# A change to a kernel

A Trainium2 kernel in Tile. Each change is traced through the code before it is run; then its result is given, and at the end why.

## The inputs

From the reference program:

~~~python
D_MODEL = 1024
BATCH = 1
SEQ = 2048
DEPTH = 2
D_MIX = D_MODEL
GLA_HEADS = 4
GLA_DK = 64
GLA_DV = 128
GLA_WIDTH = GLA_HEADS * GLA_DV
GLA_KEY_WIDTH = GLA_HEADS * GLA_DK
GLA_GATE_RANK = 16
GLA_GATE_TEMP = 16.0
GLA_CHUNK = 64
MLA_HEADS = 4
MLA_NOPE = 128
MLA_ROPE = 64
MLA_QK = MLA_NOPE + MLA_ROPE
MLA_DV = 128
MLA_WIDTH = MLA_HEADS * MLA_DV
MLA_Q_RANK = 256
MLA_KV_RANK = 128
ROPE_THETA = 10000.0
Q_BLOCK = 128
EPS = 1e-6
IN_SPLITS = (GLA_KEY_WIDTH, GLA_KEY_WIDTH, GLA_WIDTH, GLA_GATE_RANK, GLA_WIDTH,
             MLA_Q_RANK, MLA_KV_RANK, MLA_ROPE, MLA_WIDTH)
D_IN = sum(IN_SPLITS)
kernel_name = "hymba_gla_mla_hybrid_trunk"
_drawn_inputs = setup_inputs
def setup_inputs(seed: int = 0) -> dict:
    key = jax.random.key(seed)
    ks = jax.random.split(key, 16)
    f32 = jnp.float32
    def w(k, shape, fan_in):
        return jax.random.normal(k, shape, f32) * (fan_in ** -0.5)
    def gain(k, shape):
        return 1.0 + 0.02 * jax.random.normal(k, shape, f32)
    x = jax.random.normal(ks[0], (BATCH, SEQ, D_MODEL), f32)
    offsets = jax.random.randint(ks[1], (BATCH, 1), 0, 1024, dtype=jnp.int32)
    positions = offsets + jnp.arange(SEQ, dtype=jnp.int32)[None, :]
    return {
        "x": x,
        "positions": positions,
        "norm_g": gain(ks[2], (DEPTH, D_MODEL)),
        "w_in": w(ks[3], (DEPTH, D_MODEL, D_IN), D_MODEL),
        "w_gla_gate_up": w(ks[4], (DEPTH, GLA_GATE_RANK, GLA_KEY_WIDTH), GLA_GATE_RANK),
        "b_gla_gate": 0.01 * jax.random.normal(ks[5], (DEPTH, GLA_KEY_WIDTH), f32),
        "gla_norm_g": gain(ks[6], (DEPTH, GLA_DV)),
        "mla_q_norm_g": gain(ks[7], (DEPTH, MLA_Q_RANK)),
        "w_uq": w(ks[8], (DEPTH, MLA_Q_RANK, MLA_HEADS * MLA_QK), MLA_Q_RANK),
        "mla_kv_norm_g": gain(ks[9], (DEPTH, MLA_KV_RANK)),
        "w_ukv": w(ks[10], (DEPTH, MLA_KV_RANK, MLA_HEADS * (MLA_NOPE + MLA_DV)), MLA_KV_RANK),
        "q_head_g": gain(ks[11], (DEPTH, MLA_QK)),
        "k_head_g": gain(ks[12], (DEPTH, MLA_QK)),
        "w_out": w(ks[13], (DEPTH, D_MIX, D_MODEL), D_MIX),
    }
def setup_inputs(seed=0):
    import zlib
    import numpy as np
    out = dict(_drawn_inputs(seed))
    spreads = {}
    factors = {'b_gla_gate': 8.0,
     'gla_norm_g': 4.583,
     'mla_q_norm_g': 8.0,
     'mla_kv_norm_g': 8.0,
     'q_head_g': 8.0,
     'k_head_g': 8.0}
    for name, (base, spread) in spreads.items():
        noise = np.random.default_rng([zlib.crc32(name.encode()), seed]).standard_normal(out[name].shape)
        drawn = base * np.exp(spread * noise) if base else spread * noise
        out[name] = __import__('jax').numpy.asarray(drawn.astype(out[name].dtype))
    for name, factor in factors.items():
        out[name] = (out[name] * factor).astype(out[name].dtype)
    return out
~~~

## The kernel

This version passes the check below. Parts that the changes do not touch are left out, as marked.

~~~python
import math
from contextlib import ExitStack
import numpy as np
import concourse.bass as bass
import concourse.tile as tile
from concourse import mybir
from concourse._compat import with_exitstack
F32 = mybir.dt.float32
F32R = mybir.dt.float32r
I32 = mybir.dt.int32
AF = mybir.ActivationFunctionType
ALU = mybir.AluOpType
AX = mybir.AxisListType
PSUM = bass.MemoryType.PSUM
DRAM = bass.MemoryType.DRAM
P = 128
S = 2048
D = 1024
NT = S // P
KT = D // P
DEPTH = 2
HEADS = 4
EPS = 1e-6
# ... lines 24 to 26 left out
QD = 512
NQD = S // QD
NTP = 3
NQ = 4
NSTG = 3
NYC = 10
QPOS = [(0, 3), (1, 1), (1, 3), (2, 1), (2, 3), (3, 0)] + [(p, b) for p in range(3, 7) for b in (1, 3)] + [(7, 0), (7, 1)]
PRE = (2, 4, 5, 6)
PACE = [(-1.0, 0.151, 5.4, 2.1, 2, 10),
        (-0.6, 0.162, 1.8, 6.2, 3, 8)]
PEO = {mybir.EngineType.PE}
BOOT = {mybir.EngineType.PE, mybir.EngineType.Activation, mybir.EngineType.DVE}
# ... lines 39 to 46 stand in the diff
        nc.sync.dma_start(out=o, in_=i)
    cp = ctx.enter_context(tc.tile_pool(name="cp", bufs=1))
    lp = ctx.enter_context(tc.tile_pool(name="lp", bufs=2))
    up = ctx.enter_context(tc.tile_pool(name="up", bufs=NUNITS))
    hp = ctx.enter_context(tc.tile_pool(name="hp", bufs=2))
    dp = ctx.enter_context(tc.tile_pool(name="dp", bufs=1, space=DRAM))
    cst = cp.tile([P, C_KEPT], F32, name="cst")
    ident = cst[:, C_ID:C_ID + P]
    mask = cst[:, C_MASK:C_MASK + P]
    gmask = cst[:, C_GM:C_GM + P]
    tri_r = cp.tile([P, P], F32R, name="tri_r")
    ind = cst[:, C_IND:C_IND + 2]
    ones = cp.tile([P, 2], F32, name="ones")
# ... lines 60 to 65 left out
    x0 = xT.rearrange("(k p) s -> p k s", p=P)
    xd = [dp.tile([P, 4, KT, P], F32, name=f"xd{q}") for q in range(NQD)]
    sd = [dp.tile([P, QD], F32, name=f"sd{q}") for q in range(NQD)]
    gd = [dp.tile([P, 512], F32, name=f"gd{t}") for t in range(NT)]
    yd = [dp.tile([P, KT, QD], F32, name=f"yd{q}") for q in range(NQD)]
    qd = [dp.tile([P, HEADS, 2, 192], F32, name=f"qd{g}") for g in range(NG)]
    def unit(shape, dt, name):
        return up.tile(shape, dt, tag="u", name=name)
    def tr(o, i):
        k = i.shape[0]
        T.transpose(o, i, ident[:k, :k])
    def mm3(o, lh, ll, rh, rl, start, stop):
        T.matmul(o, lhsT=lh, rhs=rh, start=start, stop=False)
        T.matmul(o, lhsT=lh, rhs=rl, start=False, stop=False)
        T.matmul(o, lhsT=ll, rhs=rh, start=False, stop=stop)
    def rsq(pool, v, n, y, tag, bufs=2):
        l = pool.tile([P, n], F32, tag=tag + "l", name="rl", bufs=bufs)
        A.activation(out=l, in_=v, func=AF.Ln)
        y0 = pool.tile([P, n], F32, tag=tag + "y", name="ry", bufs=bufs)
        A.activation(out=y0, in_=l, func=AF.Exp, scale=-0.5)
        q = pool.tile([P, n], F32, tag=tag + "q", name="rq", bufs=bufs)
        V.tensor_tensor(out=q, in0=y0, in1=y0, op=ALU.mult)
        V.tensor_tensor(out=q, in0=q, in1=v, op=ALU.mult)
        V.tensor_scalar(out=q, in0=q, scalar1=-0.5, scalar2=1.5, op0=ALU.mult, op1=ALU.add)
        V.tensor_tensor(out=y, in0=y0, in1=q, op=ALU.mult)
    def addeps(v):
        V.tensor_scalar(out=v, in0=v, scalar1=EPS, scalar2=None, op0=ALU.add)
    def logsig(pool, z, n, tag, bufs=2, a=None):
        if a is None:
            a = pool.tile([P, n], F32, tag=tag, name="ls_a", bufs=bufs)
        A.activation(out=a, in_=z, func=AF.Abs)
        A.activation(out=a, in_=a, func=AF.Exp, scale=-1.0)
        A.activation(out=a, in_=a, func=AF.Ln, bias=1.0)
        V.scalar_tensor_tensor(out=a, in0=z, scalar=0.0, in1=a, op0=ALU.min, op1=ALU.subtract)
        return a
    def silu(pool, z, tag, a=None, r=None, m=None):
        if r is None:
            a = logsig(pool, z, 512, tag, a=a)
            A.activation(out=a, in_=a, func=AF.Exp)
# ... lines 105 to 117 stand in the diff
    tc.keep_in_program_order(A.preload_act_table_set("natural_log_exp_and_others"))
    pos_i = sin.rearrange("p t c -> p (t c)")[0:NT, 0:P].bitcast(I32)
    pos_f = cos.rearrange("p t c -> p (t c)")[0:NT, 0:P]
    def rotary(pool, ps):
        tr(ps[:, 0:NT], pos_f)
        pos = pool.tile([P, NT], F32, name="pos", bufs=1)
        V.tensor_copy(pos, ps[:, 0:NT])
        ang = pool.tile([P, NT, 32], F32, tag="osn", name="ang")
        V.tensor_tensor(out=ang, in0=pos.unsqueeze(2).broadcast_to([P, NT, 32]),
                        in1=cst[:, C_IF:C_IF + 32].unsqueeze(1).broadcast_to([P, NT, 32]), op=ALU.mult)
        kk = pool.tile([P, NT, 32], F32, tag="osn", name="kk")
        magic = 1.5 * 2.0 ** 23
        V.tensor_scalar(out=kk, in0=ang, scalar1=float(np.float32(1.0 / (2 * math.pi))), scalar2=magic,
                        op0=ALU.mult, op1=ALU.add)
        V.tensor_scalar(out=kk, in0=kk, scalar1=-magic, scalar2=None, op0=ALU.add)
        rest = 2 * math.pi
        for i in range(5):
# ... lines 135 to 137 left out
            else:
                c = float(np.float32(rest))
            V.scalar_tensor_tensor(out=ang, in0=kk, scalar=-c, in1=ang, op0=ALU.mult, op1=ALU.add)
            rest -= c
        lim = 3.1415925
        V.tensor_scalar(out=ang, in0=ang, scalar1=lim, scalar2=-lim, op0=ALU.min, op1=ALU.max)
        V.tensor_scalar(out=kk, in0=ang, scalar1=-1.0, scalar2=None, op0=ALU.mult)
        V.tensor_tensor(out=kk, in0=ang, in1=kk, op=ALU.max)
        V.tensor_scalar(out=kk, in0=kk, scalar1=-1.0, scalar2=math.pi / 2, op0=ALU.mult, op1=ALU.add)
        A.activation(out=cos, in_=kk, func=AF.Sin)
        tc.keep_in_program_order(A.activation(out=sin, in_=ang, func=AF.Sin))
        tc.keep_in_program_order(A.preload_act_table_set("natural_log_exp_and_others"))
        V.tensor_scalar(out=nsin, in0=sin, scalar1=-1.0, scalar2=None, op0=ALU.mult)
    def rope(eng, pool, o, i, n, c, s, ns, tag, u=None):
        if u is None:
            u = pool.tile([P, n, 64], F32, tag=tag, name="ropeu", bufs=1)
        c2 = c.unsqueeze(2).broadcast_to([P, n, 2, 32])
        eng.tensor_tensor(out=u.rearrange("p n (a b) -> p n a b", a=2),
                          in0=i.rearrange("p n (a b) -> p n a b", a=2), in1=c2, op=ALU.mult)
        w = pool.tile([P, n, 64], F32, tag=tag + "w", name="ropew", bufs=1)
        eng.tensor_tensor(out=w[:, :, 0:32], in0=i[:, :, 32:64], in1=ns, op=ALU.mult)
# ... lines 159 to 190 stand in the diff
            tc.keep_in_program_order(A.activation(out=w, in_=w3, func=AF.Copy))
            tc.keep_in_program_order(V.tensor_tensor(out=w[64:96, :], in0=w3[64:96, :], in1=w[64:96, :].bitcast(F32),
                                                     op=ALU.subtract))
        r["finish_w3"] = finish_w3
        def finish():
            sc = 192.0 ** -0.5
            tc.keep_in_program_order(V.tensor_tensor(out=r["gqk"], in0=qk2[:, 0:1], in1=qk2[:, 1:2], op=ALU.mult))
            tc.keep_in_program_order(V.tensor_scalar(out=r["gqk"], in0=r["gqk"], scalar1=sc, scalar2=None, op0=ALU.mult))
            tc.keep_in_program_order(V.tensor_scalar(out=r["gqr"], in0=r["gqr"], scalar1=sc, scalar2=None, op0=ALU.mult))
        r["finish"] = finish
    def wchunk(stage, kk, src, cols, n, name, scale, lo=None, us=None, halves=(0, 1)):
        us, pieces = wpieces(stage, kk, src, cols, n, name, scale, lo, us, halves)
        for load, split in pieces:
            load()
            split()
        return us
    def wpieces(stage, kk, src, cols, n, name, scale, lo=None, us=None, halves=(0, 1)):
# ... lines 208 to 211 left out
        def load(half, k0):
            if k0 == 0:
                for part in "hl":
                    us[part, half] = unit([P, 4, n], F32R, f"{name}_{part}{half}")
            st = sts[half, k0] = stage(half, k0)
            r0 = half * 512 + k0 * P
            if laid:
                dma(st, src[:, half * 4 + k0:half * 4 + k0 + kk, :])
                return
            for c, c_src, w in cols:
                dma(st[:, :, c:c + w], src[r0:r0 + kk * P, c_src:c_src + w].rearrange("(k p) c -> p k c", p=P))
        def split(half, k0):
            st = sts.pop((half, k0))
            hi, ll = us["h", half][:, k0:k0 + kk, :], us["l", half][:, k0:k0 + kk, :]
            if scale[0] == "rows":
                for k in range(kk):
                    g = scale[1][:, half * 4 + k0 + k:half * 4 + k0 + k + 1]
                    if lo is G and k % 2 == 1:
                        G.tensor_scalar(out=st[:, k, :], in0=st[:, k, :], scalar1=g, scalar2=None, op0=ALU.mult)
                        A.activation(out=hi[:, k, :], in_=st[:, k, :], func=AF.Copy)
                        G.tensor_tensor(out=ll[:, k, :], in0=st[:, k, :], in1=hi[:, k, :].bitcast(F32),
                                        op=ALU.subtract)
                        continue
                    A.activation(out=hi[:, k, :], in_=st[:, k, :], func=AF.Copy, scale=g)
                    V.scalar_tensor_tensor(out=ll[:, k, :], in0=st[:, k, :], scalar=g,
                                           in1=hi[:, k, :].bitcast(F32), op0=ALU.mult, op1=ALU.subtract)
            elif half == 0 and lo is V:
                A.activation(out=hi, in_=st, func=AF.Copy, scale=scale[1])
                V.scalar_tensor_tensor(out=ll, in0=st, scalar=scale[1], in1=hi.bitcast(F32),
                                       op0=ALU.mult, op1=ALU.subtract)
            else:
                if half == 0:
                    A.activation(out=st, in_=st, func=AF.Copy, scale=scale[1])
                A.activation(out=hi, in_=st, func=AF.Copy)
                lo.tensor_tensor(out=ll, in0=st, in1=hi.bitcast(F32), op=ALU.subtract)
        keys = [(half, k0) for half in halves for k0 in range(0, 4, kk)]
        return us, [(lambda i=i: load(*i), lambda i=i: split(*i)) for i in keys]
    def split_small(stage, src, n, g, hi, lo):
        sv = stage()[:, 0:n]
        dma(sv, src)
        A.activation(out=hi, in_=sv, func=AF.Copy, scale=g)
        V.scalar_tensor_tensor(out=lo, in0=sv, scalar=g, in1=hi.bitcast(F32), op0=ALU.mult, op1=ALU.subtract)
    def wk(us, k, n):
        return us["h", k // 4][:, k % 4, 0:n], us["l", k // 4][:, k % 4, 0:n]
    smalls = [{} for _ in range(DEPTH)]
    wi, wo = {}, {}
    COLS = {"mi": (w_mi, 464), "qk": (w_qk, 512), "v": (w_v, 512), "gt": (w_gt, 512), "mg": (w_mg, 512)}
    def pool_stage(pool, kk, tag="stg", bufs=3):
        return lambda n: (lambda half, k0: pool.tile([P, kk, 512], F32, tag=tag, name="stg", bufs=bufs)[:, :, 0:n])
    def wi_pieces(l, which, stage, kk=2, lo=None):
        src, n = COLS[which]
        wi[which], pieces = wpieces(stage, kk, src[l], None, n, f"w{which}{l}", ("rows", smalls[l]["g8"]),
                                    lo)
        return pieces
    def load_wi(l, which, wp):
        for load, split in wi_pieces(l, which, pool_stage(wp, 2)(COLS[which][1])):
            load()
# ... lines 269 to 276 left out
    def block(o, hT, us, n, ins=None):
        for k in range(KT):
            wh, wl = wk(us, k, n)
            mm3(o[:, 0:n], hT[:, 0, k, :], hT[:, 1, k, :], wh, wl, k == 0, k == KT - 1)
            for f in (ins or {}).get(k, ()):
                f()
    def open_work(st, l):
        wp = st.enter_context(tc.tile_pool(name=f"wp{l}", bufs=2, reuse_waits="tile"))
        pp = st.enter_context(tc.tile_pool(name=f"pp{l}", bufs=1, space=PSUM, reuse_waits="tile"))
        return wp, pp
    def acc(pp, name):
        return pp.tile([P, 512], F32, tag="acc", name=name, bufs=4)
    def gps(pp, shape, name):
        return pp.tile(shape, F32, tag="g", name=name, bufs=3)
    def x_tile(wp, name):
        return wp.tile([P, D], F32, tag="x", name=name, bufs=3)
    def hT_tile(name):
        return hp.tile([P, 2, KT, P], F32R, tag="hT", name=name)
    def x_src(l, t):
        return xt[t] if l == 0 else xd[t // 4][:, t % 4]
    def split_x(xs, hT, half, lo=None):
        ks = slice(half * 4, half * 4 + 4)
# ... lines 299 to 311 stand in the diff
    def pass1(l, wp, pp, w1, lat, hT01):
        sm = smalls[l]
        lr = w1.tile([P, 2, 3, 32], F32R, name="lr", bufs=1)
        Z = w1.tile([P, 2, 256], F32, name="Z", bufs=1)
        V.memset(lr.bitcast(F32), 0.0)
        V.memset(lr[:, :, 0:3:2, 16:17].bitcast(F32), 1.0)
        V.memset(Z, 0.0)
        lrTs, las, gts, lns, ops, qks, vps, glas = ({} for _ in range(8))
        xs, sss, hTs = {}, {}, dict(hT01)
        def prep_x(t):
            xs[t] = x_tile(wp, "xt")
            for ks in ((slice(0, 512), slice(512, 1024)) if l == 0 and t == 0 else (slice(0, D),)):
                dma(xs[t][:, ks], x_src(l, t).rearrange("p k c -> p (k c)")[:, ks])
        def prep_h(t, half):
# ... lines 326 to 345 stand in the diff
            V.tensor_scalar(out=lt[:, 0:3:2, 0:16], in0=mi[:, 448:464].unsqueeze(1).broadcast_to([P, 2, 16]),
                            scalar1=r, scalar2=None, op0=ALU.mult)
            V.scalar_tensor_tensor(out=lt[:, 1, 0:16], in0=mi[:, 448:464], scalar=r, in1=lt[:, 0, 0:16].bitcast(F32),
                                   op0=ALU.mult, op1=ALU.subtract)
            v = v3[:, t, :]
            jk = w1.tile([P, 256], F32, tag="jk", name="jk", bufs=1)
            A.activation(out=jk, in_=mi[:, 0:256], func=AF.Square, scale=1.0 / 16.0, accum_out=v[:, 0:1])
            A.activation(out=jk[:, 0:128], in_=mi[:, 256:384], func=AF.Square, scale=128.0 ** -0.5,
                         accum_out=v[:, 1:2])
            A.activation(out=jk[:, 128:192], in_=mi[:, 384:448], func=AF.Square, scale=192.0 ** -0.5,
                         accum_out=v[:, 2:3])
            V.tensor_scalar(out=v, in0=v, scalar1=rt[:, t, 2:3], scalar2=EPS, op0=ALU.mult, op1=ALU.add)
            r2 = w1.tile([P, 2], F32, name="r2")
            rsq(w1, v[:, 0:2], 2, r2, "lr2")
            V.tensor_scalar(out=r2, in0=r2, scalar1=r, scalar2=None, op0=ALU.mult)
            ln = w1.tile([P, 512], F32, tag="vs", name="ln")
            V.tensor_scalar(out=ln[:, 0:256], in0=mi[:, 0:256], scalar1=r2[:, 0:1], scalar2=None, op0=ALU.mult)
            V.tensor_scalar(out=ln[:, 256:384], in0=mi[:, 256:384], scalar1=r2[:, 1:2], scalar2=None, op0=ALU.mult)
            V.scalar_tensor_tensor(out=kpe[:, t, :], in0=mi[:, 384:448], scalar=r, in1=sm["gkr"],
                                   op0=ALU.mult, op1=ALU.mult)
            lns[t] = ln
        def lat_t(t):
            ps = gps(pp, [P, 4, P], "tp")
            ln = lns.pop(t)
# ... lines 370 to 372 left out
        def gates_a(t):
            ps = gps(pp, [P, 4, P], "tp")
            tr(ps[0:96, 0, :], lr[:, t % 2].rearrange("p a b -> p (a b)").bitcast(F32))
            lrT = w1.tile([96, P], F32R, name="lrT", bufs=1)
            A.activation(out=lrT, in_=ps[0:96, 0, :], func=AF.Copy)
            lrTs[t] = lrT
        def gates_b(t):
            lg = gps(pp, [P, 512], "lg")
            T.matmul(lg[:, 0:256], lhsT=lrTs.pop(t), rhs=sm["w3"], start=True, stop=True)
            la = logsig(w1, lg[:, 0:256], 256, "la", 1)
            lah = w1.tile([P, 2, 256], F32R, name="lah", bufs=1)
            A.activation(out=lah[:, 0, :], in_=la, func=AF.Copy)
            V.tensor_tensor(out=lah[:, 1, :], in0=la, in1=lah[:, 0, :].bitcast(F32), op=ALU.subtract)
            las[t] = la, lah
        def gates_c(t):
            la, lah = las.pop(t)
            bp = gps(pp, [P, 512], "bp")
            for i in range(2):
                T.matmul(bp[:, 0:256], lhsT=tri_r, rhs=lah[:, i, :], start=(i == 0), stop=(i == 1))
            for p in range(2):
                T.matmul(bp[:, 256 + 2 * p:258 + 2 * p], lhsT=la[:, p * P:(p + 1) * P], rhs=ind,
                         start=True, stop=True)
            ep = w1.tile([P, 256], F32, name="ep", bufs=1)
            en = w1.tile([P, 256], F32, name="en", bufs=1)
            es = w1.tile([P, 2, 2], F32, name="es", bufs=3)
            A.activation(out=ep, in_=bp[:, 0:256], func=AF.Exp)
            A.activation(out=en, in_=bp[:, 0:256], func=AF.Exp, scale=-1.0)
            A.activation(out=es, in_=bp[:, 256:260].rearrange("p (a b) -> p a b", a=2), func=AF.Exp)
            gts[t] = ep, en, es
        e2p = [None]
        def gla_b(t, qk):
            ep, en, es = gts.pop(t)
            qkp = w1.tile([P, 512], F32, name="qkp", bufs=1)
# ... lines 406 to 410 left out
            if t > 0:
                dd = w1.tile([P, 2], F32, name="dd")
                V.tensor_tensor(out=dd, in0=es[:, :, 0], in1=e2p[0], op=ALU.mult)
                Tt = w1.tile([P, 2, 256], F32, name="Tt", bufs=1)
# ... lines 415 to 417 left out
                Tr = wp.tile([P, 2, 2, 256], F32R, tag="x", name="Tr", bufs=3)
                A.activation(out=Tr[:, 0], in_=Tt, func=AF.Copy)
                V.tensor_tensor(out=Tr[:, 1], in0=Tt, in1=Tr[:, 0].bitcast(F32), op=ALU.subtract)
            kq = wp.tile([P, 4, 256], F32R, tag="stg", name="kq", bufs=3)
            A.activation(out=kq[:, 0, :], in_=qkp[:, 256:512], func=AF.Copy)
            V.tensor_tensor(out=kq[:, 1, :], in0=qkp[:, 256:512], in1=kq[:, 0, :].bitcast(F32), op=ALU.subtract)
            e2p[0] = es[:, :, 1]
            glas[t] = {"qkp": qkp, "Tt": Tt, "Tr": Tr, "kq": kq}
        def gla_qT(t):
            qkp, kq = glas[t]["qkp"], glas[t]["kq"]
            ps = gps(pp, [P, 4, P], "tp")
# ... lines 429 to 432 left out
            if t > 0:
                qv, qT = kq[:, 2:4, :], qkT[:, 0:2, :].rearrange("p a b -> p (a b)")
                A.activation(out=qv[:, 0, :], in_=qT, func=AF.Copy)
                V.tensor_tensor(out=qv[:, 1, :], in0=qT, in1=qv[:, 0, :].bitcast(F32), op=ALU.subtract)
            glas[t]["qkT"] = qkT
        def gla_at(t):
            qkT = glas[t]["qkT"]
            am = w1.tile([P, 4, P], F32, name="am", bufs=1)
            ats = [gps(pp, [P, 2, P], "at") for _ in range(2)]
            for p in range(2):
                for r in range(2):
                    rows = slice(r * 64, r * 64 + 64)
                    T.matmul(ats[r][:, p, :], lhsT=qkT[rows, 2 + p, :], rhs=qkT[rows, p, :],
                             start=True, stop=True)
            for r in range(2):
                V.tensor_tensor(out=am[:, r:4:2, :], in0=ats[r],
                                in1=gmask.unsqueeze(1).broadcast_to([P, 2, P]), op=ALU.mult)
            glas[t]["am"] = am
        def gla_v(t, vp):
            vs = w1.tile([P, 512], F32, tag="vs", name="vs")
            A.activation(out=vs, in_=vp, func=AF.Copy, scale=rt[:, t, 0:1])
            vr = wp.tile([P, 2, 512], F32R, tag="stg", name="vr", bufs=3)
            A.activation(out=vr[:, 0, :], in_=vp, func=AF.Copy, scale=rt[:, t, 0:1])
            V.tensor_tensor(out=vr[:, 1, :], in0=vs, in1=vr[:, 0, :].bitcast(F32), op=ALU.subtract)
            glas[t]["vs"], glas[t]["vr"] = vs, vr
        def gla_kv(t):
            Tt, kq, vr = glas[t]["Tt"], glas[t]["kq"], glas[t]["vr"]
            kv = gps(pp, [P, 2, 256], "kv")
# ... lines 461 to 463 left out
            for rows, cols in ((slice(0, 64), slice(0, 128)), (slice(64, 128), slice(128, 256))):
                if t == 0:
                    V.tensor_copy(Z[rows, :, cols], kv[rows, :, cols])
                else:
                    V.tensor_tensor(out=Z[rows, :, cols], in0=kv[rows, :, cols], in1=Tt[rows, :, cols],
                                    op=ALU.add)
        def gla_o(t):
            gl = glas.pop(t)
            Tr, kq, am, vs = gl["Tr"], gl["kq"], gl["am"], gl["vs"]
            op = acc(pp, "op")
            if t > 0:
                for p in range(2):
                    qs, o = slice(p * P, (p + 1) * P), op[:, p * 256:(p + 1) * 256]
                    for i, (a, b) in enumerate(((0, 0), (0, 1), (1, 0))):
                        T.matmul(o, lhsT=kq[:, 2 + a, qs], rhs=Tr[:, b, p, :], start=(p == 0 and i == 0), stop=False,
                                 skip_group_check=True)
            for h in range(HEADS):
                T.matmul(op[:, h * P:(h + 1) * P], lhsT=am[:, h, :], rhs=vs[:, h * P:(h + 1) * P],
                         start=(t == 0 and h == 0), stop=(h == HEADS - 1), skip_group_check=True)
            v4 = w1.tile([P, 4], F32, name="v4")
            jk = w1.tile([P, 256], F32, tag="jk", name="jk", bufs=1)
            for h in range(HEADS):
                A.activation(out=jk[:, 0:128], in_=op[:, h * P:(h + 1) * P], func=AF.Square,
                             scale=128.0 ** -0.5, accum_out=v4[:, h:h + 1])
            addeps(v4)
            r4 = w1.tile([P, 4], F32, name="r4")
            rsq(w1, v4, 4, r4, "r4")
            osn = w1.tile([P, 512], F32, tag="osn", name="osn")
# ... lines 492 to 494 left out
            dma(od[t], osn)
        def tail(t):
            return {2: [lambda: gla_kv(t)], 4: [lambda: gla_o(t)]}
        def go(f, *a):
            return lambda: f(*a)
        def merge(*ds):
            r = {}
            for d in ds:
                for k, v in d.items():
                    r.setdefault(k, []).extend(v)
            return r
        boot = {}
        tri = None
        def pair(p):
            a, b = 2 * p, 2 * p + 1
            more = b + 1 < NT
            bt = [{k[1]: v for k, v in boot.items() if k[0] == i and p == 0} for i in range(4)]
# ... lines 512 to 518 stand in the diff
                if l == 0:
                    A.activation(out=tri_r, in_=tri, func=AF.Copy)
# ... lines 521 to 527 stand in the diff
            if p == 2 and l == 0:
                rotary(w1, gps(pp, [P, 512], "pps"))
            wl = {}
            if not more:
                for which, blks in (("gt", (2, 3)), ("mg", (4, 5))):
# ... lines 533 to 538 stand in the diff
                        {0: [go(prep_x, b + 1)]} if more else {}))
            gla_b(a, qk)
            vp = acc(pp, "vp")
            block(vp, hTs[a], wi["v"], 512,
                  merge({0: [go(gates_b, b)], 1: [go(lat_t, b)], 3: [go(gla_qT, a)], 6: [go(gla_at, a), go(gates_c, b)]}, bt[3],
                        wl.get(3, {})))
# ... lines 545 to 578 stand in the diff
                pm[2][1]()
# ... lines 580 to 590 stand in the diff
                pv = wi_pieces(l, "v", pool_stage(wp, 2)(512))
                pv[0][0]()
                pv[1][0]()
                boot.update({(1, 1): [pv[0][1], pv[2][0]], (1, 3): [pv[1][1], pv[3][0]], (1, 5): [pv[2][1]],
                             (2, 1): [pv[3][1]]})
            pair(0)
            sm["finish"]()
        for p in range(1, NT // 2):
            pair(p)
        gt = acc(pp, "gt")
        block(gt, pass2.hT[0], wi["gt"], 512, merge(tail(NT - 1), {0: [go(pass2.prep, l, wp, 1)]}))
        return gt
    class pass2:
        hT = {}
        @staticmethod
        def prep(l, wp, t):
            hf = x_tile(wp, "hf2")
            dma(hf, x_src(l, t).rearrange("p k c -> p (k c)"))
            hT = hT_tile("hT2")
            hv = hf.rearrange("p (k c) -> p k c", k=KT)
            A.activation(out=hT[:, 0], in_=hv, func=AF.Copy)
            V.tensor_tensor(out=hT[:, 1], in0=hv, in1=hT[:, 0].bitcast(F32), op=ALU.subtract)
            pass2.hT[t] = hT
        @staticmethod
        def run(l, wp, pp, w2, gt0, lat):
            sm = smalls[l]
            go = lambda f, *a: (lambda: f(*a))
# ... lines 618 to 623 left out
            stage = lambda name: wp.tile([P, 2, 512], F32, tag="stg", name=name, bufs=3)
            gens = Gens(l, w2, lambda name: acc(pp, name).rearrange("p (a b) -> p a b", a=2),
                        lambda: gps(pp, [P, 2, 256], "tp"), alloc_q,
                        lambda: stage("stg")[:, 0, :], 1, lat)
            for b in range(NT // 4):
                ts_ = slice(4 * b, 4 * b + 4)
                rope(G, w2, kpe[:, ts_, :], kpe[:, ts_, :], 4, cos[:, ts_, :], sin[:, ts_, :], nsin[:, ts_, :],
                     "qr")
            uq = w2.tile([P, 2, 2, 768], F32R, name="uq", bufs=1)
            for k in range(2):
                for c in range(2):
                    cs = slice(c * 384, c * 384 + 384)
                    split_small(gens.ast, w_uq[l, k * P:(k + 1) * P, cs], 384, sm["mqg"][:, k:k + 1],
                                uq[:, 0, k, cs], uq[:, 1, k, cs])
            qlats = {}
            def qlat(t):
# ... lines 640 to 642 left out
                G.tensor_copy(lh, lat[:, 0:2, tok])
                G.tensor_tensor(out=ll, in0=lat[:, 0:2, tok], in1=lh.bitcast(F32), op=ALU.subtract)
                qlats[t] = lh, ll
            def queries(t):
                lh, ll = qlats.pop(t)
# ... lines 648 to 652 left out
                for c in range(2):
                    qp = (acc(pp, "qp") if c else pp.tile([P, 512], F32, tag="tp", name="qp"))[:, 0:384]
# ... lines 655 to 658 left out
                for h, qp in enumerate(qps):
                    A.activation(out=qs[:, h, :], in_=qp, func=AF.Square, scale=192.0 ** -0.5, accum_out=v4[:, h:h + 1])
                addeps(v4)
                rsq(w2, v4, HEADS, r4, "rq")
                for h, qp in enumerate(qps):
# ... lines 664 to 666 left out
                    else:
                        A.activation(out=qs[:, h, 0:128], in_=qp[:, 0:128], func=AF.Copy, scale=r4[:, h:h + 1])
# ... lines 669 to 684 left out
                ps = gps(pp, [P, 4, P], "tp")
# ... lines 686 to 711 left out
            for p in range(NT // 2):
                a, b = 2 * p, 2 * p + 1
                more = b + 1 < NT
# ... lines 715 to 734 left out
    class Gens:
# ... lines 736 to 762 left out
        def kv(self, h, g):
# ... lines 764 to 773 left out
            for i in range(2):
                A.activation(out=st[:, i, 256:384], in_=kvp[:, i, 0:128], func=AF.Square, scale=192.0 ** -0.5,
                             accum_out=v2[:, i:i + 1])
# ... lines 777 to 820 left out
    def phase_b(l, pre, lat):
        sm = smalls[l]
        goff, gratio, slead, slast, vlead, ypos = PACE[l]
        with tc.tile_pool(name=f"bp{l}", bufs=2, reuse_waits="tile") as bpl, \
                tc.tile_pool(name=f"bps{l}", bufs=1, space=PSUM, reuse_waits="tile") as bps:
# ... lines 826 to 829 left out
                        lambda: bps.tile([P, 2, 256], F32, tag="tp", name="tp", bufs=NTP), alloc_q,
                        lambda: bpl.tile([P, 512], F32, tag="stg", name="stg", bufs=NSTG), 2, lat)
# ... lines 832 to 896 left out
                    ps = bps.tile([P, 2, 256], F32, tag="tp", name="tp", bufs=NTP)
# ... lines 898 to 935 left out
                        ps = bps.tile([P, 2, 256], F32, tag="tp", name="tp", bufs=NTP)
# ... lines 937 to 985 left out
                wo[c] = wchunk(lambda hf, k0: bpl.tile([P, 512], F32, tag="stg", name="stg", bufs=NSTG).unsqueeze(1),
                               1, w_out[l], [(0, c * 512, 512)], 512, f"wo{c}_{l}", ("gla", sm["glag"]), lo,
                               us=wo.get(c), halves=(half,))
# ... lines 989 to 1026 left out
                    st = bpl.tile([P, 512], F32, tag="stg", name="stg", bufs=NSTG)
# ... lines 1028 to 1037 left out
    def phase_c(l, wc, pp, yu):
        more = l + 1 < DEPTH
# ... lines 1040 to 1042 left out
        ys, sts, xs, ac = {}, {}, {}, {}
        for k in range(4):
            ys[0, k] = yu[k // 2][:, k % 2]
        xn, hT01 = {}, {}
        def prep_x(t):
            xn[t] = wc.tile([P, D], F32, tag="x", name="xt", bufs=2)
            dma(xn[t], x_src(l + 1, t).rearrange("p k c -> p (k c)"))
        def prep_h(t, half):
# ... lines 1051 to 1054 left out
            st = sts[q, k // 2] = wc.tile([P, 2, 512], F32, tag="stg", name="yst", bufs=3)
# ... lines 1056 to 1067 left out
        def part(ps, q, m, ks, ins=None):
            c, cs = m // 4, slice((m % 4) * P, (m % 4 + 1) * P)
            for k in ks:
                wh, wl = wk(wo[c], k, 512)
# ... lines 1072 to 1075 left out
        def done(ps, q, m):
# ... lines 1077 to 1086 left out
            sq = wc.tile([P, QD], F32, tag="sq", name="sq", bufs=1)
            A.activation(out=sq, in_=xc, func=AF.Square)
            G.tensor_tensor(out=ac[q], in0=ac[q], in1=sq, op=ALU.add)
            if m == KT - 1:
                dma(sd[q], ac.pop(q))
        go = lambda f, *a: (lambda: f(*a))
# ... lines 1093 to 1099 left out
        for q in range(NQD):
            if q == 1 and more:
                wm = wi_pieces(l + 1, "mi", lambda half, k0: wc.tile([P, 2, 512], F32, tag="stg", name="stg",
# ... lines 1103 to 1105 left out
            if q == 0:
                for m in range(3):
                    head[m] = acc(pp, "co")
                    part(head[m], q, m, range(4))
            for m in range(KT):
                ins = {}
                if m + 3 < KT:
                    ins.setdefault(0, []).append(go(xload, q, m + 3))
                elif not last:
                    ins.setdefault(0, []).append(go(xload, q + 1, m + 3 - KT))
                if wm:
                    ld, sp = wm.pop(0)
                    ins.setdefault(1, []).append(ld)
                    ins.setdefault(5, []).append(sp)
                if not last and m in (4, 5, 6):
                    ins.setdefault(2, []).append(go(yload, q + 1, 2 * (m - 4)))
                if not last and m == KT - 1:
                    ins.setdefault(0, []).append(go(ysplit, q + 1, 0))
                    ins.setdefault(1, []).append(go(ysplit, q + 1, 1, G))
                    for k in range(2, KT):
                        ins.setdefault(k, []).append(go(ysplit, q + 1, k, G if k % 3 == 1 else V))
                    ins.setdefault(2, []).insert(0, go(yload, q + 1, 6))
                if last and more:
                    if m == 4:
                        ins.setdefault(0, []).append(lambda: load_wi(l + 1, "qk", wc))
                    for t in range(2):
                        if m == 3 + t:
                            ins.setdefault(3, []).append(go(prep_x, t))
                        if m == 5 + t:
                            ins.setdefault(2, []).append(go(prep_h, t, 0))
                            ins.setdefault(3, []).append(go(prep_h, t, 1))
                if m in head:
                    part(head[m], q, m, range(4, KT), ins)
                    for k in range(4):
                        for f in ins.get(k, ()):
                            f()
                else:
                    ps = head[m] = acc(pp, "co")
                    part(ps, q, m, range(KT), ins)
                done(head.pop(m), q, m)
        return hT01
    hT01 = {}
    for l in range(DEPTH + 1):
        if l > 0:
            with tc.tile_pool(name=f"wc{l}", bufs=2, reuse_waits="tile") as wc, \
                    tc.tile_pool(name=f"pc{l}", bufs=1, space=PSUM, reuse_waits="tile") as pc, \
                    tc.manual_schedule(engines=PEO):
                hT01 = phase_c(l - 1, wc, pc, yu)
        if l == DEPTH:
            break
        with tc.tile_pool(name=f"lt{l}", bufs=1, reuse_waits="tile") as ltp:
            lat = ltp.tile([P, 3, S], F32, name="lat")
            with ExitStack() as st:
                wp, pp = open_work(st, l)
                with tc.manual_schedule(engines=PEO):
                    with tc.tile_pool(name=f"w1{l}", bufs=2, reuse_waits="tile") as w1:
                        gt = pass1(l, wp, pp, w1, lat, hT01)
# ... lines 1163 to 1170 stand in the diff
    c[:, C_ID:C_ID + P] = np.eye(P)
    c[:, C_MASK:C_MASK + P] = np.where(i[None, :] <= i[:, None], 0.0, -1e30)
    c[:, C_GM:C_GM + P] = (i[:, None] <= i[None, :])
    s, t = i[:, None], i[None, :]
    tri = np.where((t < 64) & (s > t) & (s < 64), -1.0, 0.0) + np.where((t >= 64) & (s >= 64) & (s <= t), 1.0, 0.0)
    c[:, C_TRI:C_TRI + P] = tri / 16.0
    c[:64, C_IND] = 1.0 / 16.0
    c[64:, C_IND + 1] = 1.0 / 16.0
    e = -np.arange(0, 64, 2, dtype=np.float32) / np.float32(64)
    c[:, C_IF:C_IF + 32] = np.power(np.float32(10000.0), e, dtype=np.float32)[None, :]
    return c
def _laid(inputs):
    a = dict(inputs)
    a["xT"] = inputs["x"][0].T
    a["xt"] = np.asarray(inputs["x"][0]).reshape(NT, P, KT, P).transpose(0, 3, 2, 1)
    w = np.asarray(inputs["w_in"])
    groups = {"w_mi": np.r_[1552:2000, 1024:1040], "w_qk": np.r_[0:512], "w_v": np.r_[512:1024],
# ... lines 1188 to 1193 stand in the diff
    from concourse.bass_utils import run_bass_kernel_spmd
    nc = bacc.Bacc("TRN2", target_bir_lowering=False, num_devices=1)
    arrays, args = {}, []
    laid = _laid(inputs)
    for name in _INS:
        a = np.ascontiguousarray(laid[name])
        arrays[f"in_{name}"] = a
        args.append(nc.dram_tensor(f"in_{name}", a.shape, mybir.dt.from_np(a.dtype), kind="ExternalInput").ap())
    arrays["in_consts"] = _consts()
    args.append(nc.dram_tensor("in_consts", (P, C_TOT), F32, kind="ExternalInput").ap())
    args.append(nc.dram_tensor("out", (D, S), F32, kind="ExternalOutput").ap())
    with tile.TileContext(nc, schedule_with_timeline_sim=True) as tc:
        trunk(tc, *args)
    r = run_bass_kernel_spmd(nc, [arrays], core_ids=[0])
    return np.ascontiguousarray(r.results[0]["out"].T)[None]
~~~

## The check

Each version is built for the chip and then run in the instruction-level simulator with its race detector on. The run must end, and the outputs must be finite and agree with the reference within bounds. A version can fail by a data race, a semaphore race, a deadlock, NaN or inf, wrong values, a read of memory that it has not written, or a refusal by the build. The simulator fills memory that was never written with NaN and refuses most reads of bytes that still belong to an earlier tile. Tile gives a tile its slot at its first write; tiles of one tag take their slots in the order in which the code first writes them, while other ready work may be reordered; a deadlock over slots is found when the kernel is built.

## Change 1, to the kernel above

~~~diff
--- before.py
+++ after.py
@@ -39,8 +39,8 @@
 C_ID, C_MASK, C_GM, C_IND, C_IF, C_TRI = 0, 128, 256, 384, 386, 418
 C_KEPT, C_TOT = 418, 546
 @with_exitstack
-def trunk(ctx: ExitStack, tc: tile.TileContext, xT, xt, positions, norm_g, w_mi, w_qk, w_v, w_gt, w_mg, w_up, b_up, gla_g,
-          mq_g, w_uq, mkv_g, w_ukv, q_g, k_g, w_out, consts, out):
+def trunk(ctx: ExitStack, tc: tile.TileContext, x, xT, xt, positions, w_mi, w_qk, w_v, w_gt, w_mg, pk, w3s,
+          w_uq, w_ukv, w_out, consts, out):
     nc = tc.nc
     V, A, T, G = nc.vector, nc.scalar, nc.tensor, nc.gpsimd
     def dma(o, i):
@@ -105,13 +105,10 @@
             V.tensor_tensor(out=a, in0=z, in1=a, op=ALU.mult)
             return a
         a = pool.tile([P, 512], F32, tag=tag, name="ls_a")
-        A.activation(out=a, in_=z, func=AF.Abs, scale=r)
-        A.activation(out=a, in_=a, func=AF.Exp, scale=-1.0)
-        A.activation(out=a, in_=a, func=AF.Ln, bias=1.0)
-        V.tensor_scalar(out=m, in0=z, scalar1=0.0, scalar2=r, op0=ALU.min, op1=ALU.mult)
-        G.tensor_tensor(out=a, in0=m, in1=a, op=ALU.subtract)
+        V.tensor_scalar(out=m, in0=z, scalar1=r, scalar2=None, op0=ALU.mult)
+        logsig(pool, m, 512, tag, a=a)
         A.activation(out=a, in_=a, func=AF.Exp)
-        V.scalar_tensor_tensor(out=a, in0=z, scalar=r, in1=a, op0=ALU.mult, op1=ALU.mult)
+        V.tensor_tensor(out=a, in0=m, in1=a, op=ALU.mult)
         return a
     od = [dp.tile([P, 512], F32, name=f"od{t}") for t in range(NT)]
     G.memset(ones, 1.0)
@@ -159,32 +156,17 @@
         eng.tensor_tensor(out=w[:, :, 32:64], in0=i[:, :, 0:32], in1=s, op=ALU.mult)
         eng.tensor_tensor(out=o, in0=u, in1=w, op=ALU.add)
     def layer_g8(l):
-        g8 = lp.tile([P, KT], F32, name="g8")
-        dma(g8, norm_g[l].rearrange("(k p) -> p k", p=P))
-        smalls[l]["g8"] = g8
+        r = smalls[l]
+        r["pk"] = lp.tile([P, 142], F32, name="pk")
+        dma(r["pk"][:, 0:14], pk[l, :, 0:14])
+        r["g8"], r["glag"], r["mqg"], r["mkvg"] = (r["pk"][:, a:b] for a, b in ((0, 8), (8, 9), (9, 11), (11, 12)))
     def layer_small(l):
-        def sdma(o, i):
-            (nc.gpsimd if l == 0 else nc.sync).dma_start(out=o, in_=i)
         r = smalls[l]
-        r["glag"] = lp.tile([P, 1], F32, name="glag")
-        sdma(r["glag"], gla_g[l].rearrange("(k p) -> p k", p=P))
-        r["mqg"] = lp.tile([P, 2], F32, name="mqg")
-        sdma(r["mqg"], mq_g[l].rearrange("(k p) -> p k", p=P))
-        r["mkvg"] = lp.tile([P, 1], F32, name="mkvg")
-        sdma(r["mkvg"], mkv_g[l].rearrange("(k p) -> p k", p=P))
-        qk2 = lp.tile([P, 2], F32, name="qk2")
-        sdma(qk2[:, 0:1], q_g[l, 0:P].rearrange("(k p) -> p k", p=P))
-        sdma(qk2[:, 1:2], k_g[l, 0:P].rearrange("(k p) -> p k", p=P))
+        dma(r["pk"][:, 14:142], pk[l, :, 14:142])
+        qk2, r["gqr"], r["gkr"] = (r["pk"][:, a:b] for a, b in ((12, 14), (14, 78), (78, 142)))
         r["gqk"] = lp.tile([P, 1], F32, name="gqk")
-        r["gqr"] = lp.tile([P, 64], F32, name="gqr")
-        sdma(r["gqr"], q_g[l, P:192].partition_broadcast(P))
-        r["gkr"] = lp.tile([P, 64], F32, name="gkr")
-        sdma(r["gkr"], k_g[l, P:192].partition_broadcast(P))
         w3 = lp.tile([96, 256], F32, name="w3", bufs=1)
-        V.memset(w3, 0.0)
-        for i in range(3):
-            sdma(w3[32 * i:32 * i + 16, :], w_up[l])
-            sdma(w3[32 * i + 16:32 * i + 17, :], b_up[l].unsqueeze(0))
+        dma(w3, w3s[l])
         r["w3"] = lp.tile([96, 256], F32R, name="w3r", bufs=1)
         def finish_w3():
             w = r["w3"]
@@ -299,13 +281,10 @@
         xv = xs.rearrange("p (k c) -> p k c", k=KT)[:, ks, :]
         A.activation(out=hT[:, 0, ks, :], in_=xv, func=AF.Copy)
         (lo or V).tensor_tensor(out=hT[:, 1, ks, :], in0=xv, in1=hT[:, 0, ks, :].bitcast(F32), op=ALU.subtract)
-    def norm(pool, ps, ss, t, n):
-        for i in range(n):
-            T.matmul(ps[:, 2 * i:2 * i + 2], lhsT=ss[:, i * P:(i + 1) * P], rhs=ones, start=True, stop=True)
-        v = pool.tile([P, n], F32, tag=f"xv{n}", name="xv")
-        V.tensor_scalar(out=v, in0=ps[:, 0:2 * n:2], scalar1=1.0 / D, scalar2=EPS, op0=ALU.mult, op1=ALU.add)
-        r = pool.tile([P, n], F32, tag=f"xs{n}", name="xs")
-        rsq(pool, v, n, r, f"xr{n}")
+    def norm(pool, v, t, n):
+        addeps(v)
+        r = pool.tile([P, n], F32, tag=f"xs{n}", name="xs", bufs=1)
+        rsq(pool, v, n, r, f"xr{n}", 1)
         V.tensor_copy(rt[:, t:t + n, 0], r)
         V.tensor_scalar(out=rt[:, t:t + n, 1], in0=r, scalar1=0.125, scalar2=None, op0=ALU.mult)
         V.tensor_tensor(out=rt[:, t:t + n, 2], in0=r, in1=r, op=ALU.mult)
@@ -326,20 +305,25 @@
             if half == 0:
                 hTs[t] = hT_tile("hT")
             split_x(xs[t], hTs[t], half)
-        def prep_s(t):
-            sq = wp.tile([P, D], F32, tag="stg", name="sq", bufs=3)
-            G.tensor_tensor(out=sq, in0=xs[t], in1=xs[t], op=ALU.mult)
-            for n in (512, 256):
-                G.tensor_tensor(out=sq[:, 0:n], in0=sq[:, 0:n], in1=sq[:, n:2 * n], op=ALU.add)
-            sss[t] = w1.tile([P, P], F32, tag="ss", name="ss")
-            G.tensor_tensor(out=sss[t], in0=sq[:, 0:P], in1=sq[:, P:2 * P], op=ALU.add)
-        def prep_n(t):
-            norm(w1, pp.tile([P, 8], F32, tag="tp", name="tp"), sss.pop(t), t, 1)
+        def norm_load(p):
+            sss[p] = [wp.tile([P, D], F32, tag="stg", name="xn", bufs=3) for _ in range(2)]
+            for i in range(2):
+                dma(sss[p][i], x[(2 * p + i) * P:(2 * p + i + 1) * P, :])
+        def norm_p(p):
+            v = w1.tile([P, 2], F32, tag="xv", name="xv")
+            for i, xn in enumerate(sss.pop(p)):
+                A.activation(out=xn, in_=xn, func=AF.Square, scale=1.0 / 32.0, accum_out=v[:, i:i + 1])
+            norm(w1, v, 2 * p, 2)
         def load_s(q):
             sss[q] = w1.tile([P, QD], F32, tag="ss", name="ss", bufs=1)
             dma(sss[q], sd[q])
         def norm_q(q):
-            norm(w1, pp.tile([P, 8], F32, tag="tp", name="tp"), sss.pop(q), 4 * q, 4)
+            ps, ss = pp.tile([P, 8], F32, tag="tp", name="tp"), sss.pop(q)
+            for i in range(4):
+                T.matmul(ps[:, 2 * i:2 * i + 2], lhsT=ss[:, i * P:(i + 1) * P], rhs=ones, start=True, stop=True)
+            v = w1.tile([P, 4], F32, tag="xv", name="xv")
+            V.tensor_scalar(out=v, in0=ps[:, 0:8:2], scalar1=1.0 / D, scalar2=None, op0=ALU.mult)
+            norm(w1, v, 4 * q, 4)
         def lat_chain(t, mi):
             lt = lr[:, t % 2]
             r = rt[:, t, 0:1]
@@ -512,7 +496,7 @@
             mi = acc(pp, "mi")
             block(mi, hTs[a], wi["mi"], 464,
                   merge(bt[0], tail(a - 1) if p else {}, {0: [go(prep_h, b, 0)], 2: [go(prep_h, b, 1)]} if p else {},
-                        {7: [go(prep_n, a)]} if l == 0 else {4: [go(norm_q, p // 2)]} if p % 2 == 0 else {}))
+                        {2: [go(norm_q, 0)]} if l > 0 and p == 0 else {}))
             lat_chain(a, mi)
             if p == 0:
                 sm["finish_w3"]()
@@ -521,7 +505,7 @@
             mi = acc(pp, "mi")
             if l > 0 and p % 2 == 1 and more:
                 load_s(p // 2 + 1)
-            block(mi, hTs[b], wi["mi"], 464, merge({6: [go(prep_n, b)]} if l == 0 else {}, {3 if p else 5: [go(gates_a, a)], 5 if p else 7: [go(gates_b, a)]}, bt[1]))
+            block(mi, hTs[b], wi["mi"], 464, merge({3 if p else 5: [go(gates_a, a)], 5 if p else 7: [go(gates_b, a)]}, bt[1]))
             lat_chain(b, mi)
             if p == 1 and l == 0:
                 tc.keep_in_program_order(V.tensor_copy(pos_f, pos_i))
@@ -533,6 +517,8 @@
                     pc = wi_pieces(l, which, pool_stage(wp, 2)(512))
                     for i, (load, split) in enumerate(pc):
                         wl.setdefault(blks[i // 2], {})[2 + 4 * (i % 2)] = [load, split]
+            if l == 0 and more:
+                norm_load(p + 1)
             qk = acc(pp, "qk")
             block(qk, hTs[a], wi["qk"], 512,
                   merge({1: [go(lat_t, a)], 4: [go(gates_c, a)], 5: [go(gates_a, b)]}, bt[2], wl.get(2, {}),
@@ -545,34 +531,39 @@
             gla_v(a, vp)
             qk = acc(pp, "qk")
             block(qk, hTs[b], wi["qk"], 512,
-                  merge(tail(a), {0: [go(prep_x, b + 2)] + ([go(prep_s, b + 1)] if l == 0 else []), 6: [go(prep_h, b + 1, 0)]} if more
+                  merge(tail(a), {0: [go(prep_x, b + 2)], 6: [go(prep_h, b + 1, 0)]} if more
                         else {0: [go(pass2.prep, l, wp, 0)]}, wl.get(4, {})))
             gla_b(b, qk)
             vp = acc(pp, "vp")
             block(vp, hTs[b], wi["v"], 512,
                   merge({3: [go(gla_qT, b)], 6: [go(gla_at, b)]},
-                        {0: [go(prep_h, b + 1, 1)] + ([go(prep_s, b + 2)] if l == 0 else [])} if more else {}, wl.get(5, {})))
+                        {0: [go(prep_h, b + 1, 1)], 4: [go(norm_p, p + 1)] if l == 0 else [go(norm_q, p // 2 + 1)] if p % 2 else []} if more else {}, wl.get(5, {})))
             gla_v(b, vp)
         with tc.manual_schedule(engines=BOOT):
             if l == 0:
-                prep_x(0)
+                xs[0] = x_tile(wp, "xt")
+                xh = lambda i: dma(xs[0][:, i * 512:(i + 1) * 512],
+                                   xt[0].rearrange("p k c -> p (k c)")[:, i * 512:(i + 1) * 512])
+                xh(0)
                 layer_g8(0)
                 pm = wi_pieces(0, "mi", boot_stage("mi"))
                 pq = wi_pieces(0, "qk", boot_stage("qk"))
                 pv = wi_pieces(0, "v", pool_stage(wp, 2)(512))
-                for load, _ in pm:
+                pm[0][0]()
+                xh(1)
+                for load, _ in pm[1:]:
                     load()
                 prep_x(1)
+                dma(cst[:, 0:C_MASK], consts[:, 0:C_MASK])
+                layer_small(0)
+                norm_load(0)
                 for load, _ in pq:
                     load()
-                dma(cst[:, 0:C_MASK], consts[:, 0:C_MASK])
-                layer_small(0)
-                dma(pos_i, positions.rearrange("a (t p) -> (a t) p", p=P))
                 dma(cst[:, C_MASK:C_KEPT], consts[:, C_MASK:C_KEPT])
                 tri = w1.tile([P, P], F32, tag="ss1", name="tri", bufs=1)
                 dma(tri, consts[:, C_TRI:C_TOT])
+                dma(pos_i, positions.rearrange("a (t p) -> (a t) p", p=P))
                 prep_h(0, 0)
-                prep_s(0)
                 pm[0][1]()
                 prep_h(0, 1)
                 pm[1][1]()
@@ -580,11 +571,10 @@
                 pm[3][1]()
                 prep_h(1, 0)
                 prep_h(1, 1)
-                prep_s(1)
+                norm_p(0)
                 pv[0][0]()
-                pv[1][0]()
                 boot.update({(0, 4): [pq[0][1]], (0, 6): [pq[1][1]], (1, 2): [pq[2][1]],
-                             (1, 5): [pq[3][1], pv[2][0]], (2, 1): [pv[0][1], pv[3][0]], (2, 4): [pv[1][1]],
+                             (1, 5): [pq[3][1], pv[1][0]], (2, 1): [pv[0][1], pv[2][0], pv[3][0]], (2, 4): [pv[1][1]],
                              (2, 7): [pv[2][1]], (3, 2): [pv[3][1]]})
             else:
                 load_s(0)
@@ -1163,8 +1153,7 @@
                     with tc.tile_pool(name=f"w2{l}", bufs=2, reuse_waits="tile") as w2:
                         pre = pass2.run(l, wp, pp, w2, gt, lat)
             yu = phase_b(l, pre, lat)
-_INS = ["xT", "xt", "positions", "norm_g", "w_mi", "w_qk", "w_v", "w_gt", "w_mg", "w_gla_gate_up", "b_gla_gate", "gla_norm_g", "mla_q_norm_g", "w_uq",
-        "mla_kv_norm_g", "w_ukv", "q_head_g", "k_head_g", "w_out"]
+_INS = ["x", "xT", "xt", "positions", "w_mi", "w_qk", "w_v", "w_gt", "w_mg", "smalls", "w3s", "w_uq", "w_ukv", "w_out"]
 def _consts():
     c = np.zeros((P, C_TOT), np.float32)
     i = np.arange(P)
@@ -1188,6 +1177,17 @@
               "w_gt": np.r_[1040:1552], "w_mg": np.r_[2000:2512]}
     for name, c in groups.items():
         a[name] = w[:, :, c].reshape(DEPTH, KT, P, len(c)).transpose(0, 2, 1, 3)
+    by = lambda n, k: np.asarray(inputs[n]).reshape(DEPTH, -1, P)[:, 0:k].transpose(0, 2, 1)
+    qg, kg = (np.asarray(inputs[n]) for n in ("q_head_g", "k_head_g"))
+    every = lambda v: np.broadcast_to(v[:, None, :], (DEPTH, P, v.shape[1]))
+    a["smalls"] = np.concatenate([by("norm_g", 8), by("gla_norm_g", 1), by("mla_q_norm_g", 2), by("mla_kv_norm_g", 1),
+                                  qg[:, 0:P, None], kg[:, 0:P, None], every(qg[:, P:]), every(kg[:, P:])], axis=2)
+    w3 = np.zeros((DEPTH, 96, 256), np.float32)
+    for i in range(3):
+        w3[:, 32 * i:32 * i + 16] = inputs["w_gla_gate_up"]
+        w3[:, 32 * i + 16] = inputs["b_gla_gate"]
+    a["w3s"] = w3
+    a["x"] = np.asarray(inputs["x"])[0]
     return a
 def kernel(**inputs):
     import concourse.bacc as bacc
~~~

### Trace

1. Hunks in order.
- Signature: new DRAM inputs `x`, `pk`, `w3s`; the small gain inputs go.
- `silu` with `r`: `m = z*r`, `logsig(..., a=a)`, then `m*a`; the GpSimd op goes.
- `layer_g8`, `layer_small`: one tile `pk` [128,142] in `lp` (bufs 2), two DMAs, gains become slices; `w3` comes by one DMA.
- `norm` takes `v` directly; `xs{n}` and the `rsq` scratch get bufs 1.
- `prep_s`, `prep_n` go. `norm_load` takes two "stg" tiles [128,1024] in `wp` (3 slots); `norm_p` squares in place with `accum_out`; `norm_q` owns its matmuls.
- `pair`: `norm_q(0)` at block 0, k=2; `norm_load(p+1)` before block 2; `norm_p` or `norm_q` at block 5, k=4.
- Boot: reordered loads, `norm_load(0)`, `norm_p(0)`, `pv` loads moved.
- `_INS`, `_laid`: `smalls`, `w3s`, `x`.

2. Do names and offsets agree? `_INS` has 14 names, and the signature has 14 before `consts, out`, with `smalls` landing on `pk`. The columns are 8+1+2+1+1+1+64+64 = 142, and the slices (0,8), (8,9), (9,11), (11,12), (12,14), (14,78), (78,142) follow that order. `by` gives `[l,p,k] = g[l,k*128+p]`, the old `"(k p) -> p k"`. `w3s` holds the zeros the removed memset wrote. `finish()` scales `gqr` in place inside `pk`, once per layer. The call of `layer_g8(1)` is left out. The packing matches.

3. Is `silu` the same function? With `a` given, `logsig(m)` yields min(m,0) − ln(1+exp(−|m|)). Exp gives sigmoid(m), times `m` gives silu(z·r), as before. The space of `m` is set in a left-out caller; VectorE already wrote it, and ScalarE can read SBUF or PSUM. The `scalar_tensor_tensor` has `a` in SBUF, so at most one input is in PSUM.

4. Does `norm_p` give the mean square? `x[(2p+i)*128 : ...]` puts tokens on partitions. Square with scale 1/32 gives x²/1024, summed over 1024 columns. `addeps` follows, and `rt[:, 2p:2p+2, :]` is written. The Trainium skill, ScalarE activation tables: per-element evaluation and per-set limits, says the accumulator output sums fp32 results along the free dimension. The same call form appears in `lat_chain`. Each `v` column is written before `addeps` reads it. In `norm_q`, `ps[:, 0:8:2]` times 1/D and then eps reproduces the old value.

5. Is `rt` written before it is read? Layer 0: `norm_p(0)` in boot precedes `lat_chain(0)`. `norm_p(p+1)` runs in block 5 of pair p for p=0..6, covering tiles 2..15. Layer 1: `norm_q(0)` at pair 0; `load_s(1)` in pair 1 and `norm_q(1)` in its block 5, before tile 4 in pair 2. Pairs 3 and 5 give q=2, 3. Pair 7 has `more` false and needs none. The earlier write touches `rt[:, 4q:4q+4]` only, which earlier tiles no longer share. Every tile is covered.

6. Boot slots of "stg". The body of `boot_stage` is left out, so the tags of the `pm` and `pq` stages are not known. The printed lines use xn0, xn1 and `pv[0]`: three slots. xn0 and xn1 are freed by `norm_p(0)`, traced before `pv[0][0]()`; it needs only their DMAs, ScalarE and VectorE, no matmul. If `boot_stage` drew on "stg" for `pq`, those loads would follow xn and wait on the Squares. ScalarE ops ahead of the Squares (`prep_h`, `pm` splits) depend on loads issued before `norm_load(0)`. No cycle appears in the printed lines.

7. Pair 0 slots, blocks 0 to 5. `pv1` loads at (1,5), so pv0 and pv1 are live. `norm_load(1)` before block 2 writes xn2 into the third slot. xn3 needs pv0's slot, and pv0's split is traced at (2,1): `[pv[0][1], pv[2][0], pv[3][0]]`. That split needs only pv0's load and `g8`, so xn3 can get the slot once it runs. Now pv1, xn2, xn3 are live. pv2 needs a slot; pv1's split at (2,4) frees one. pv3 needs another; pv2's split at (2,7) frees it. After block 2, `gla_b(0)` writes `kq` ("stg"); it needs pv3 freed, by the split at (3,2). Live then: xn2, xn3, kq0.

8. The next "stg" write is `vr` in `gla_v(0)`: `vr = wp.tile([P, 2, 512], F32R, tag="stg", name="vr", bufs=3)`. Which slot can it take? kq0 is read by `gla_kv(0)`, which also reads `vr` (`Tt, kq, vr = ...`), so kq0 is not freed first. vr0 therefore needs xn2 or xn3 released, by the Squares of `norm_p(1)`, traced at block 5, k=4, later than `gla_v(0)`. Whether this is a cycle depends on whether ScalarE may run those Squares ahead of the `vr` write.

9. The engines under manual order. Boot opens `with tc.manual_schedule(engines=BOOT):`, and `BOOT = {PE, Activation, DVE}`. By indentation `pair(0)` and `sm["finish"]()` sit at the level inside that `with`, while `for p in range(1, NT // 2):` is outside. So in pair 0, ScalarE and VectorE are held to traced order. The Trainium skill, PSUM — Partial Sum Buffer, states that the ScalarE queue is strict FIFO. The ScalarE order is then `A.activation(out=vr[:, 0, :], ...)` first, and the Squares on xn2 and xn3 later. The `vr` write waits for a slot, and the three holders are released only by the Squares behind it or by `gla_kv(0)`, which needs `vr`. Each waits on the other.

10. Correction check on step 7 under the same order. The pv splits stand on ScalarE and VectorE before the `kq` write and depend on loads alone. On the sync queue, xn3's load precedes pv2's and waits on pv0's split, which does not need pv2. Step 7 resolves, so the first block is at vr0. The count agrees with the passing code: there `sq` came at block 4, k=0, with kq0 and vr0 live, exactly three, and GpSimd freed it.

11. Later pairs, for layer 0. With only PE fixed, pair 1 has kq1 and vr1 freed by `tail(1)` in block 0, then xn4, xn5, Tr in "x", kq2, and vr2. vr2 again needs an xn slot. There the scheduler may run the Squares early, since their inputs are ready; the `xv` tag has 2 slots and `xs2` one. That alone could resolve. Layer 1 has no xn tiles.

12. Space. "stg" was already 4096 bytes per partition (`sq`, [2,512] fp32), so xn adds nothing. `pk` is 568 bytes per slot, against separately padded small tiles before. Nothing here grows, and no sum is needed.

13. Weighing. Values, operands and first writes close in steps 2 to 5. The slot cycle of steps 8 and 9 holds on every schedule if the manual order fixes ScalarE in pair 0: xn2, xn3 and kq0 fill "stg" when vr0 is due. The meaning of `manual_schedule` is read from its name and engine set, which is the remaining doubt. A slot deadlock is found at build, before any run, so the forecast is a deadlock.

Verdict before the run: it deadlocks (chance of passing: 17 in 100).

### Result

The version deadlocked.

~~~text
DeadlockException: Deadlock detected!
Tile kq_443 (needed by I-444, InstActivation from kernel.py::406) is waiting for a slot of tag 'stg' of pool 'wp0' (bufs=3); all of that tag's slots are held by stg_397, xn_371, xn_372.
If the tiles on a line above must be live at the same time, raise bufs= for their tag or give some of them another tag.
  line 1205, in kernel: with tile.TileContext(nc, schedule_with_timeline_sim=True) as tc:
~~~

## Trying a fix

The message has `kq_443`, written by I-444, waiting on "stg", whose three slots `stg_397`, `xn_371` and `xn_372` hold. The two `xn` are what `norm_load(p + 1)` takes before block 2 of pair 0. `stg_397` is likely the last `v` stage: its split `pv[3][1]` stands at (3, 2), and `bt[3]` goes to the block after `gla_b(a, qk)`. ScalarE keeps traced order there, so `kq` stands ahead of that split and of `norm_p(1)`. Step 7 placed the split too early; the `vr` wait of steps 8 and 9 would follow. The early `norm_load(p + 1)` set this off. A repair must keep the `xn` pair out of "stg" until `kq` and `vr` of tile a are released. Block 4 after `tail(a)` does so without more space.

~~~diff
--- before.py
+++ after.py
@@ -518,6 +518,4 @@
                     for i, (load, split) in enumerate(pc):
                         wl.setdefault(blks[i // 2], {})[2 + 4 * (i % 2)] = [load, split]
-            if l == 0 and more:
-                norm_load(p + 1)
             qk = acc(pp, "qk")
             block(qk, hTs[a], wi["qk"], 512,
@@ -532,5 +530,6 @@
             qk = acc(pp, "qk")
             block(qk, hTs[b], wi["qk"], 512,
-                  merge(tail(a), {0: [go(prep_x, b + 2)], 6: [go(prep_h, b + 1, 0)]} if more
+                  merge(tail(a), {0: [go(prep_x, b + 2)], 5: [go(norm_load, p + 1)] if l == 0 else [],
+                                  6: [go(prep_h, b + 1, 0)]} if more
                         else {0: [go(pass2.prep, l, wp, 0)]}, wl.get(4, {})))
             gla_b(b, qk)
~~~

At k = 5 of block 4, `gla_kv(a)` and `gla_o(a)` are already traced, so both slots of tile a come free without later work. The `xn` pair takes two, `kq` of tile b the third, and `norm_p(p + 1)` at k = 4 of block 5 frees two before `vr`. In pair 0 the `v` stages alone peak at three, and two are split before `kq`. No tile is added. A later fault hidden by this early build stop is the remaining risk, a modest one. Chance of passing: 83 in 100.

The patched version passed the check.

The run confirms that with `norm_load(p + 1)` at k = 5 of block 4 the build orders every instruction and the outputs hold; the patched version was not run on a chip. It cures the fault: the first writes of the `xn` pair now stand in the code after those of tile a's `kq` and `vr` and after all their readers, so neither write waits for an `xn` slot. The try's "must" is too strong. The build message also names a larger `bufs=` or another tag, whose space was not checked, and the first `xn` may take the slot that `pv[3]` frees while tile a's `kq` and `vr` are still held. It gives up overlap of these loads with blocks 2 and 3. Whether pairs after 0 needed the move was not tested alone.

## Why change 1 failed

The deciding rule comes from the code: `pair(0)` lies under `tc.manual_schedule(engines=BOOT)`, with Activation and DVE in `BOOT`, so a ScalarE write that lacks a slot cannot be passed by the ScalarE reader that would release one. The original kernel also has `(3, 2): [pv[3][1]]`, but there that stage alone held "stg" at the `kq` write, and two slots were free.

On a chip. The build stops while the instructions are being ordered, so no program exists and nothing reaches a chip.

The trace in hindsight. The right source, the wrong waiter: steps 8 and 9 found `xn` holding two slots under fixed ScalarE order, but the build stops one write earlier, at `kq`.

Step 7, "Live then: xn2, xn3, kq0", is false: `kq` never gets a slot, and `pv[3]`, the only stage whose split is traced after the `kq` write, holds the third. Step 10, "The pv splits stand ... before the `kq` write", is false: three do, and `pv[3][1]` at `(3, 2)` follows `gla_b`. "The first block is at vr0" falls with it, as does step 13's "kq0 fill". Steps 8 and 9 carry the same error: they count kq0 among the three holders and make the `vr` write the waiter. No run reached that wait, and the patched version removes its ground too.

The result supports step 13's open reading of `manual_schedule`: with ScalarE and VectorE both freely ordered, that split could have run first. Steps 2, 3 and 6 rested partly on left-out lines.

To carry over. When a change puts long-lived tiles on a shared pool tag inside a `manual_schedule` region, list the holders at every later first write of that tag. Where no slot is free, check that some holder can be released without that write: its readers and writers on the write's own engine, if that engine's order is fixed, must be traced before the write, and its readers and writers elsewhere must not depend on the write or stand behind work that does. Count readers and writers placed in a later block.
